# A change to a kernel

A Trainium2 kernel in Tile for eight cores. Each change is traced through the code before it is run; then its result is given, and at the end why.

## The inputs

From the reference program:

~~~python
D_MODEL = 1024
BATCH = 1
SEQ = 1024
DEPTH = 2
CHUNK = 64
HEAD_DIM = 64
A_Q_HEADS = 6
A_KV_HEADS = 2
A_GROUP = A_Q_HEADS // A_KV_HEADS
WINDOW = 128
A_PREV_CHUNKS = WINDOW // CHUNK - 1
A_BAND = (A_PREV_CHUNKS + 1) * CHUNK
B_HEADS = 6
B_QK_DIM = 32
B_V_DIM = 2 * B_QK_DIM
Q_BLOCK = 128
POOL_WINDOWS = (2, 4, 8, 16)
C_GROUPS = len(POOL_WINDOWS)
C_GROUP_DIM = 64
A_WIDTH = A_Q_HEADS * HEAD_DIM
B_WIDTH = B_HEADS * B_V_DIM
C_WIDTH = C_GROUPS * C_GROUP_DIM
MIX_WIDTH = A_WIDTH + B_WIDTH + C_WIDTH
IN_SPLITS = (A_Q_HEADS * HEAD_DIM, A_KV_HEADS * HEAD_DIM, A_KV_HEADS * HEAD_DIM,
             B_HEADS * 2 * B_QK_DIM, B_HEADS * 2 * B_QK_DIM, B_WIDTH, C_WIDTH)
IN_WIDTH = sum(IN_SPLITS)
IN_OFFSETS = tuple(int(v) for v in np.cumsum(IN_SPLITS)[:-1])
N_REL_BUCKETS = 32
REL_MAX_DISTANCE = 128
N_ATTN_HEADS = A_Q_HEADS + B_HEADS
D_FF = 2816
CONV_WIDTH = 3
LN_EPS = 1e-5
SUBLN_EPS = 1e-5
NEG_INF = -1e30
ALPHA = (2 * DEPTH) ** 0.25
def setup_float32(seed: int = 0) -> dict:
    key = jax.random.key(0)
    ks = jax.random.split(key, 24)
    f32 = jnp.float32
    nrm = lambda k, shape, sc: jax.random.normal(k, shape, f32) * sc
    return {
        'x': nrm(ks[0], (BATCH, SEQ, D_MODEL), 1.0),
        'w_in': nrm(ks[1], (DEPTH, D_MODEL, IN_WIDTH), D_MODEL ** -0.5),
        'a_sink': nrm(ks[2], (DEPTH, A_Q_HEADS), 0.5),
        'lam_q1': nrm(ks[3], (DEPTH, B_QK_DIM), 0.1),
        'lam_k1': nrm(ks[4], (DEPTH, B_QK_DIM), 0.1),
        'lam_q2': nrm(ks[5], (DEPTH, B_QK_DIM), 0.1),
        'lam_k2': nrm(ks[6], (DEPTH, B_QK_DIM), 0.1),
        'b_subln_g': 1.0 + nrm(ks[7], (DEPTH, B_V_DIM), 0.02),
        'c_pool_w': nrm(ks[8], (DEPTH, C_GROUPS, C_GROUP_DIM, C_GROUP_DIM), C_GROUP_DIM ** -0.5),
        'c_scale': 1.0 + nrm(ks[9], (DEPTH, C_WIDTH), 0.1),
        'w_o': nrm(ks[10], (DEPTH, MIX_WIDTH, D_MODEL), BETA * MIX_WIDTH ** -0.5),
        'ln1_g': 1.0 + nrm(ks[11], (DEPTH, D_MODEL), 0.02),
        'ln1_b': nrm(ks[12], (DEPTH, D_MODEL), 0.02),
        'w_up': nrm(ks[13], (DEPTH, D_MODEL, 2 * D_FF), D_MODEL ** -0.5),
        'conv_w': nrm(ks[14], (DEPTH, CONV_WIDTH, 2 * D_FF), CONV_WIDTH ** -0.5),
        'conv_b': nrm(ks[15], (DEPTH, 2 * D_FF), 0.02),
        'w_down': nrm(ks[16], (DEPTH, D_FF, D_MODEL), BETA * D_FF ** -0.5),
        'ln2_g': 1.0 + nrm(ks[17], (DEPTH, D_MODEL), 0.02),
        'ln2_b': nrm(ks[18], (DEPTH, D_MODEL), 0.02),
        'rel_bias': nrm(ks[19], (N_REL_BUCKETS, N_ATTN_HEADS), 0.5),
    }
def setup_float32(seed=0):
    import zlib
    import numpy as np
    out = dict(_drawn_inputs(seed))
    spreads = {}
    factors = {'a_sink': 8.0,
     'lam_q1': 8.0,
     'lam_k1': 3.223,
     'lam_q2': 3.785,
     'lam_k2': 3.257,
     'b_subln_g': 8.0,
     'conv_b': 6.463}
    for name, (base, spread) in spreads.items():
        noise = np.random.default_rng([zlib.crc32(name.encode()), seed]).standard_normal(out[name].shape)
        drawn = base * np.exp(spread * noise) if base else spread * noise
        out[name] = jnp.asarray(drawn.astype(out[name].dtype))
    for name, factor in factors.items():
        out[name] = (out[name] * factor).astype(out[name].dtype)
    return out
def setup_inputs():
    return {k: jnp.asarray(v).astype(jnp.bfloat16) for k, v in setup_float32(0).items()}
~~~

## The kernel

This version passes the check below. Parts that the changes do not touch are left out, as marked.

~~~python
import math
from contextlib import ExitStack
import numpy as np
import concourse.bass as bass
from concourse import mybir
BF = mybir.dt.bfloat16
F32 = mybir.dt.float32
AF = mybir.ActivationFunctionType
ALU = mybir.AluOpType
AX = mybir.AxisListType
NP_BF = mybir.dt.np(BF) if hasattr(mybir.dt, "np") else None
ENG = {mybir.EngineType.PE, mybir.EngineType.Activation, mybir.EngineType.DVE, mybir.EngineType.Pool,
       mybir.EngineType.SP}
GROUP = [list(range(8))]
NEG = -1e30
ALPHA = 4.0 ** 0.25
FT = [(0, 128), (128, 128), (256, 96)]
def input_shard_spec():
    c = ("core_a", "core_b", "hbm")
    return {"x": (None, c, None), "w_down": (None, c, None)}
def _bucket(rel):
    n = np.abs(rel)
    large = 8 + (np.log(np.maximum(n, 1).astype(np.float32) / np.float32(8))
                 / np.float32(math.log(16)) * np.float32(8)).astype(np.int32)
    large = np.minimum(large, 15)
    return np.where(rel > 0, 16, 0) + np.where(n < 8, n, large)
# ... lines 27 to 53 left out
def kernel(tc, ins, outs):
# ... lines 55 to 60 left out
    pid = nc.partition_id()
    prev = (pid + 7) % 8
    notfirst = (pid + 7) // 8
    with (
# ... lines 65 to 70 left out
        tc.tile_pool(name="dram", bufs=1, space=bass.MemoryType.DRAM) as dp,
        tc.manual_schedule(engines=ENG),
    ):
        def bank(b, nb=1, dt=F32):
            n = 512 * nb * (1 if dt == F32 else 2)
            return pp.tile([128, n], dt, name=f"b{b}", tag=f"b{b}_{nb}_{dt}", offset=2048 * b)
        class Coll:
            def __init__(self, outs_, sems):
                self.st, self.outs = ExitStack(), outs_
                self.cc = self.st.enter_context(tc.collective(replica_groups=GROUP, shared_outs=outs_, sems=sems))
            def send(self, i, src, **kw):
                self.cc.remote_dma_broadcast_einops(self.outs[i], src, remote_sem=self.cc.sems[i], **kw)
            def close(self):
                for i, o in enumerate(self.outs):
                    self.cc.wait_inc(self.cc.sems[i], 16, acquire=[o])
                self.st.close()
        def open_kv():
            halall = ap.tile([128, 8, 288], BF, name="halall")
            kvall = ap.tile([128, 2, 8, 384], BF, name="kvall", tag="xa")
            return halall, kvall, Coll([halall[:], kvall[:, 0], kvall[:, 1]], 3)
        kvs = open_kv()
        oh = cp.tile([32, 384], BF, name="oh")
        nc.scalar.dma_start(out=oh[:], in_=d_oh[:, :])
        rb = cp.tile([32, 12], BF, name="rb")
        nc.scalar.dma_start(out=rb[:], in_=ins["rel_bias"][:, :])
        ids = cp.tile([128, 256], BF, name="ids")
        nc.scalar.dma_start(out=ids[:], in_=d_id[:, :])
        ident, anti = ids[:, 0:128], ids[:, 128:256]
        x_sb = ap.tile([128, 1024], BF, name="x_sb", tag="mixT")
        nc.sync.dma_start(out=x_sb[:], in_=ins["x"][0])
        WG = ((384, 640), (1792, 2048), (1024, 1792), (0, 384), (640, 1024))
        def load_win(l, groups=WG, w=None):
            if w is None:
                w = wp.tile([128, 8, 2048], BF, name="w_in", tag="w_in")
            src = ins["w_in"][l].rearrange("(k p) n -> p k n", p=128)
            for a, b in groups:
                nc.sync.dma_start(out=w[:, :, a:b], in_=src[:, :, a:b])
            return w
        w_in = {0: load_win(0, WG[:2])}
        mask = cp.tile([128, 512], BF, name="mask")
        sq_ = nc.gpsimd
        rb15 = cp.tile([128, 12], BF, name="rb15")
        warmj = cp.tile([128, 512], BF, name="junk")
# ... lines 114 to 116 left out
        misc = cp.tile([128, 257], F32, name="misc")
        nc.gpsimd.dma_start(out=misc[:], in_=d_misc[bass.ds(notfirst, 1), :, :].rearrange("o p f -> p (o f)"))
        sink = cp.tile([128, 2, 6], BF, name="sink")
        sq_.dma_start(out=sink[:], in_=ins["a_sink"][:, :].unsqueeze(0).to_broadcast([128, 2, 6]))
        lams = cp.tile([128, 4, 2, 32], BF, name="lams")
        rows = cp.tile([70, 128], BF, name="rows")
        cvr = cp.tile([8, 704], BF, name="cvr")
        wbd = cp.tile([128, 2, 2, 128], BF, name="wbd")
        nc.vector.memset(wbd[:].rearrange("p a b c -> p (a b c)").bitcast(F32), 0.0)
        def load_rows():
            for i, n in enumerate(("lam_q1", "lam_k1", "lam_q2", "lam_k2")):
                sq_.dma_start(out=lams[:, i], in_=ins[n][:, :].unsqueeze(0).to_broadcast([128, 2, 32]))
            for i in range(2):
                sq_.dma_start(out=wbd[64 * i:64 * i + 64, :, :, 64 * i:64 * i + 64].rearrange("p l t d -> p (l t) d"),
                              in_=ins["c_pool_w"][:, :, :, :].rearrange("l (t g) c d -> g c (l t) d", g=2)[i])
            sq_.dma_start(out=rows[64:68, :], in_=ins["c_scale"][:, :].rearrange("l (k p) -> (l k) p", p=128))
            sq_.dma_start(out=rows[68:70, 0:64], in_=ins["b_subln_g"][:, :])
            sq_.dma_start(out=rows[68:70, 64:128], in_=ins["b_subln_g"][:, :])
            for i, n in enumerate(("ln1_g", "ln1_b", "ln2_g", "ln2_b")):
                sq_.dma_start(out=rows[16 * i:16 * i + 16, :], in_=ins[n][:, :].rearrange("l (k p) -> (l k) p", p=128))
        gB = cp.tile([128, 1024], BF, name="gB")
        bB = cp.tile([128, 1024], BF, name="bB")
        def load_late():
            for gu in range(2):
                off = pid * 352 + 2816 * gu
                nc.sync.dma_start(out=cvr[0:6, 352 * gu:352 * gu + 352],
                                  in_=ins["conv_w"][:, :, :].rearrange("l i n -> (l i) n")[:, bass.ds(off, 352)])
                nc.sync.dma_start(out=cvr[6:8, 352 * gu:352 * gu + 352], in_=ins["conv_b"][:, bass.ds(off, 352)])
            nc.sync.dma_start(out=gB[:], in_=ins["ln2_g"][1:2, :].to_broadcast([128, 1024]))
            nc.sync.dma_start(out=bB[:], in_=ins["ln2_b"][1:2, :].to_broadcast([128, 1024]))
        def gate(dst, after):
            nc.gpsimd.tensor_copy(dst, after)
        def load_wo(l, after):
            wo = wp.tile([128, 8, 1024], BF, name="w_o", tag="w_o")
            gate(wo[:, 0, 0:1], after)
            nc.sync.dma_start(out=wo[:], in_=ins["w_o"][l].rearrange("(k p) n -> p k n", p=128))
            return wo
        def load_wu(l):
            wu = wp.tile([128, 8, 704], BF, name="w_up", tag="w_up")
            src = ins["w_up"][l].rearrange("(k p) n -> p k n", p=128)
            for gu in range(2):
                nc.sync.dma_start(out=wu[:, :, 352 * gu:352 * gu + 352],
                                  in_=src[:, :, bass.ds(pid * 352 + 2816 * gu, 352)])
            return wu
        def load_wd(l, after):
            wd = wp.tile([128, 3, 1024], BF, name="w_dn", tag="w_dn")
            gate(wd[:, 0, 0:1], after)
            nc.sync.dma_start(out=wd[:, 0:2, :], in_=ins["w_down"][l, 0:256, :].rearrange("(k p) n -> p k n", p=128))
            nc.sync.dma_start(out=wd[0:96, 2, :], in_=ins["w_down"][l, 256:352, :])
            return wd
        w_o, w_u, w_d = {}, {}, {}
        mhalf = cp.tile([128, 8], F32, name="mhalf")
        nc.vector.memset(mhalf[:], -0.5)
        junk = warmj
        mone = cp.tile([128, 1], F32, name="mone")
        nc.vector.memset(mone[:], -1.0)
        tiny = cp.tile([128, 2], F32, name="tiny")
        nc.vector.memset(tiny[:], 0.0)
        qbp = cp.tile([128, 12, 128], BF, name="qbp")
        nc.vector.memset(qbp[:].rearrange("p a b -> p (a b)").bitcast(F32), 0.0)
        akx = cp.tile([128, 2, 2, 192], BF, name="akx")
        nc.vector.memset(akx[:].rearrange("p a b c -> p (a b c)").bitcast(F32), 0.0)
        def warm(n, b=7):
            p = bank(b)
            for _ in range(n):
                nc.tensor.matmul(p[:], junk[:, 0:128], junk[:], start=True, stop=True)
        def table(f):
            nc.scalar.activation(tiny[:, 1:2], tiny[:, 0:1], f)
        def transpose_in(src, evac, b0):
            for j in range(4):
                p = bank(b0 + j, 1, BF)
                for k in (2 * j, 2 * j + 1):
                    nc.tensor.transpose(p[:, (k - 2 * j) * 128:(k - 2 * j + 1) * 128], src[k // 4][:, k % 4 * 128:(k % 4 + 1) * 128], ident)
                evac(p, j)
# ... lines 191 to 194 left out
        lsb = cp.tile([12, 384], BF, name="lsb")
        nc.vector.tensor_copy(lsb[:], p[0:12, 0:384])
        ldr = dp.tile([12, 384], BF, name="ldr")
        nc.sync.dma_start(out=ldr[:], in_=lsb[:])
        load_win(0, WG[2:3], w_in[0])
        near = ap.tile([128, 12, 256], BF, name="near", tag="actT")
        lap = ldr[:]
        def load_near(h0):
            nc.sync.dma_start(out=near[:, h0:h0 + 6], in_=bass.AP(lap.tensor, lap.offset + h0 * 384, [[1, 128], [384, 6], [1, 256]]))
# ... lines 204 to 206 left out
        xT = ap.tile([128, 8, 128], BF, name="xT", tag="xT", bufs=2)
        def ev0(p, j):
            dst = xT[:, 2 * j:2 * j + 2, :].rearrange("p k s -> p (k s)")
            (nc.scalar.copy if j % 2 else nc.vector.tensor_copy)(dst, p[:, 0:256])
        transpose_in((x_sb[:, 0:512], x_sb[:, 512:1024]), ev0, 0)
        warm(6)
        biasA = cp.tile([128, 6, 256], BF, name="biasA")
        biasB = cp.tile([128, 6, 1024], BF, name="biasB")
        fulls = [ap.tile([128, 4, 1920], BF, name="full", tag="xb"), wp.tile([128, 2, 1920], BF, name="full2", tag="w_o")]
# ... lines 216 to 224 left out
        def bias_a():
            for g in range(3):
                p = bank((4, 5, 7)[g])
                nc.tensor.matmul(p[:], anti, near[:, 2 * g:2 * g + 2, :], start=True, stop=True)
                nc.vector.tensor_tensor(out=biasA[:, 2 * g:2 * g + 2, :], in0=p[:].rearrange("p (a b) -> p a b", a=2),
                                        in1=mask[:, 256:512].unsqueeze(1).to_broadcast([128, 2, 256]), op=ALU.add)
        def bias_b():
            for g in range(3):
                full = fulls[g // 2][:, 2 * (g % 2):2 * (g % 2) + 2, :]
                p = bank((4, 5, 7)[g])
                nc.tensor.matmul(p[:], anti, near[:, 6 + 2 * g:8 + 2 * g, :], start=True, stop=True)
                nc.vector.tensor_tensor(out=full[:, :, 768:1024], in0=p[:].rearrange("p (a b) -> p a b", a=2),
                                        in1=mask[:, 0:256].unsqueeze(1).to_broadcast([128, 2, 256]), op=ALU.add)
                nc.vector.tensor_copy(biasB[:, 2 * g:2 * g + 2, :], full[:, :, bass.ds((7 - pid) * 128, 1024)])
        vec = cp.tile([128, 70], F32, name="vec")
        lam_init = [0.8 - 0.6 * math.exp(-0.3 * l) for l in range(2)]
        def vec_params():
            p = bank(7, 1, BF)
            nc.tensor.transpose(p[:, 0:70], rows[:, :], ident[0:70, 0:70])
            nc.vector.tensor_copy(vec[:], p[:, 0:70])
            nc.vector.tensor_scalar_mul(vec[:, 64:68], vec[:, 64:68], 1.0 / ALPHA)
            for l in range(2):
                nc.vector.tensor_scalar_mul(vec[:, 68 + l:69 + l], vec[:, 68 + l:69 + l],
                                            8.0 * (1.0 - lam_init[l]) / ALPHA)
        cv = cp.tile([128, 2, 3, 8], F32, name="cv")
        def conv_params():
            p = bank(6, 1, BF)
            for gu in range(2):
                for t, (o, n) in enumerate(FT):
                    i = gu * 3 + t
                    nc.tensor.transpose(p[0:n, i * 8:i * 8 + 8], cvr[:, 352 * gu + o:352 * gu + o + n], ident[0:8, 0:8])
            pv = p[:, 0:48].rearrange("p (g t c) -> p g t c", g=2, t=3)
            nc.vector.tensor_copy(cv[:, :, 0:2, :], pv[:, :, 0:2, :])
            nc.vector.tensor_copy(cv[0:96, :, 2, :], pv[0:96, :, 2, :])
        lt = cp.tile([128, 2, 2, 32], F32, name="lt")
        ls = cp.tile([128, 2, 2], F32, name="ls")
        neglam = cp.tile([128, 2], F32, name="neglam")
        def lam_params():
            for i in range(2):
                nc.vector.tensor_tensor(out=lt[:, i], in0=lams[:, 2 * i], in1=lams[:, 2 * i + 1], op=ALU.mult)
            nc.vector.tensor_reduce(out=ls[:], in_=lt[:], axis=AX.X, op=ALU.add)
            nc.scalar.activation(ls[:], ls[:], AF.Exp)
            nc.vector.tensor_tensor(out=neglam[:], in0=ls[:, 1], in1=ls[:, 0], op=ALU.subtract)
            for l in range(2):
                nc.vector.tensor_scalar_add(neglam[:, l:l + 1], neglam[:, l:l + 1], -lam_init[l])
        def layer_norm(z):
            st = sm.tile([128, 2, 6], F32, name="st")
            mv = sm.tile([128, 2], F32, name="mv")
            rs = sm.tile([128, 2], F32, name="rsd")
            for h in range(2):
                nc.vector.bn_stats(out=st[:, h, :], in_=z[h][:])
            nc.vector.bn_aggr(out=mv[:], in_=st[:].rearrange("p a b -> p (a b)"))
            nc.vector.tensor_scalar_add(rs[:, 0:1], mv[:, 1:2], 1e-5 / ALPHA ** 2)
            nc.gpsimd.tensor_tensor(out=rs[:, 0:1], in0=rs[:, 0:1], in1=mhalf[:, 0:1], op=ALU.pow)
            nc.vector.scalar_tensor_tensor(out=rs[:, 1:2], in0=mv[:, 0:1], scalar=-1.0, in1=rs[:, 0:1],
                                           op0=ALU.mult, op1=ALU.mult)
            return mv, rs
        def normed(z, rs, dt):
            n = [wk.tile([128, 512], dt, name=f"nrm{h}", tag=f"nrm{h}", bufs=1) for h in range(2)]
            nc.scalar.activation(n[0][:], z[0][:], AF.Identity, bias=rs[:, 1:2], scale=rs[:, 0:1])
            nc.vector.tensor_scalar(n[1][:], z[1][:], rs[:, 0:1], rs[:, 1:2], op0=ALU.mult, op1=ALU.add)
            return n
        def ln_T(z, gcol, bcol, warmup):
# ... lines 288 to 290 left out
            xt = ap.tile([128, 8, 128], BF, name="xT", tag="xT", bufs=2)
            def ev(p, j):
                for k in (2 * j, 2 * j + 1):
                    src = p[:, (k - 2 * j) * 128:(k - 2 * j + 1) * 128]
                    g, b = vec[:, gcol + k:gcol + k + 1], vec[:, bcol + k:bcol + k + 1]
                    if j % 2:
                        nc.vector.tensor_scalar(xt[:, k, :], src, g, b, op0=ALU.mult, op1=ALU.add)
                    else:
                        nc.scalar.activation(xt[:, k, :], src, AF.Identity, bias=b, scale=g)
            transpose_in(n, ev, 2)
            return xt
        def residual(z, xt):
            for k in range(8):
                nc.tensor.matmul(z[k // 4][:, k % 4 * 128:(k % 4 + 1) * 128], xt[:, k, :], ident, start=(k % 4 == 0), stop=False,
                                 skip_group_check=True)
        for l in range(2):
            w = w_in[l]
            HK, HV, HC = 0, 128, 256
            KT, VB = 0, 384
            hal = ap.tile([128, 288], BF, name="hal")
            kv = ap.tile([128, 768], BF, name="kv")
            def projT(dst, cols):
                for k in range(8):
                    nc.tensor.matmul(dst, cols(k), xT[:, k, :], start=(k == 0), stop=(k == 7))
            def projR(dst, a, b):
                for k in range(8):
                    nc.tensor.matmul(dst, xT[:, k, :], w[:, k, a:b], start=(k == 0), stop=(k == 7))
# ... lines 318 to 321 left out
            cx = wk.tile([128, 2, 144], F32, name="cx")
# ... lines 323 to 333 left out
            vpx = ap.tile([128, 128], BF, name="vpx")
# ... lines 335 to 338 left out
            for j in range(3):
                projT(p[:, j * 128:(j + 1) * 128], lambda k: w[:, k, 1024 + 128 * j:1152 + 128 * j])
            nc.vector.tensor_copy(kv[:, KT:KT + 384], p[:, 0:384])
            cc.send(1, kv[:, KT:KT + 384], repeat="R p f -> S p R f")
            p = bank(1)
            projR(p[:, 0:384], 1408, 1792)
            nc.scalar.copy(kv[:, VB:VB + 384], p[:, 0:384])
            cc.send(2, kv[:, VB:VB + 384], repeat="R p f -> S p R f")
            cc.close()
            if l == 0:
                bias_a()
                bias_b()
            nc.vector.tensor_copy(biasA[:, :, 0], sink[:, l, :])
            qa = ap.tile([128, 3, 128], BF, name="qa")
            p = bank(2)
            for j in range(3):
                projT(p[:, j * 128:(j + 1) * 128], lambda k: w[:, k, 128 * j:128 * j + 128])
            nc.scalar.mul(qa[:].rearrange("p a b -> p (a b)"), p[:, 0:384], 0.125)
            hk = ap.tile([128, 64], BF, name="hk")
            nc.vector.tensor_copy(hk[:], halall[:, bass.ds(prev, 1), HK + 64:HK + 128].rearrange("p o f -> p (o f)"))
            for g in range(2):
                for e in range(2):
                    nc.vector.tensor_copy(akx[64 * e:64 * e + 64, g, e, 0:64], hk[64 * g:64 * g + 64, :])
            nc.vector.tensor_copy(vpx[64:128, :], halall[64:128, bass.ds(prev, 1), HV:HV + 128].rearrange("p o f -> p (o f)"))
            nc.vector.tensor_scalar_mul(
                cx[:, :, 0:16],
                halall[:, bass.ds(prev, 1), HC:HC + 32].rearrange("p o (t s) -> p (o t) s", t=2), misc[:, 256:257])
            mixT = ap.tile([128, 8, 128], BF, name="mixT", tag="mixT")
            s2 = wk.tile([128, 2, 144], F32, name="s2")
            s4 = wk.tile([128, 2, 144], F32, name="s4")
# ... lines 369 to 371 left out
            s8 = wk.tile([128, 144], F32, name="s8")
            s16 = wk.tile([128, 144], F32, name="s16")
            eng.tensor_add(s8[:, 7:144], s4[:, 1, 7:144], s4[:, 1, 3:140])
            eng.tensor_add(s16[:, 15:144], s8[:, 15:144], s8[:, 7:136])
            mean = wk.tile([128, 2, 128], F32, name="mean")
# ... lines 377 to 381 left out
            yc = wk.tile([128, 2, 128], BF, name="yc")
            eng.tensor_sub(yc[:], mean[:], cx[:, :, 16:144])
            nmA = sm.tile([128, 6], F32, name="nmA")
            sA = sm.tile([128, 6], F32, name="sA")
            pA = ap.tile([128, 6, 256], BF, name="pA")
# ... lines 387 to 401 left out
            for j in range(3):
                projT(p[:, j * 128:(j + 1) * 128], lambda k: w[:, k, 640 + 128 * j:768 + 128 * j])
            pv = p[:, 0:384].rearrange("p (a b) -> p a b", a=3)
            for b in range(4):
                dst = qbp[32 * b:32 * b + 32].rearrange("p (j b) s -> p j b s", b=4)[:, :, b, :]
                nc.vector.tensor_scalar_mul(dst, pv[32 * b:32 * b + 32], 32.0 ** -0.5)
            if l == 0:
                load_rows()
            if l == 0:
                w_o[0] = load_wo(0, kvall[:, 1, 0, 0:1])
# ... lines 412 to 417 left out
            nmB = sm.tile([128, 12], F32, name="nmB")
            sB = sm.tile([128, 12], F32, name="sB")
            rB = sm.tile([128, 6], F32, name="rB")
            cB = sm.tile([128, 6], F32, name="cB")
            sl = sm.tile([128, 6], F32, name="sl")
            ep = sm.tile([128, 6], F32, name="ep")
            ss = sm.tile([128, 6], F32, name="ss")
            S, E, W, D = {}, {}, {}, {}
            def qk(i):
                S[i] = bank(2 * (i % 2), 2)
                for hf in range(2):
                    nc.tensor.matmul(S[i][:, hf * 512:(hf + 1) * 512], qbp[:, i, :],
                                     kvall[:, 0, 4 * hf:4 * hf + 4, i // 4 * 128:(i // 4 + 1) * 128],
                                     start=True, stop=True)
            def score(i):
                sb_ = wk.tile([128, 1024], F32, name="sb_", tag="hc", bufs=3)
                nc.vector.tensor_tensor_reduce(out=sb_[:], in0=S[i][:], in1=biasB[:, i // 2, :], scale=-1.0, scalar=3.0e38,
                                               op0=ALU.add, op1=ALU.min, accum_out=nmB[:, i:i + 1])
                S[i] = sb_
            def expo(i):
                E[i] = wk.tile([128, 1024], BF, name=f"e{i % 2}", tag=f"ho{i % 2}")
                nc.scalar.activation(E[i][:], S[i][:], AF.Exp, bias=nmB[:, i:i + 1], scale=-1.0,
                                     accum_out=sB[:, i:i + 1])
            def smalls(h):
                if h < 5:
                    nc.gpsimd.tensor_scalar_mul(sl[:, h:h + 1], sB[:, 2 * h:2 * h + 1], neglam[:, l:l + 1])
                e = nc.gpsimd if h < 5 else nc.vector
                if h < 5:
                    e.tensor_tensor(out=rB[:, h:h + 1], in0=sB[:, 2 * h + 1:2 * h + 2], in1=mone[:], op=ALU.pow)
                    e.tensor_tensor(out=cB[:, h:h + 1], in0=rB[:, h:h + 1], in1=sl[:, h:h + 1], op=ALU.mult)
                else:
                    e.reciprocal(rB[:, h:h + 1], sB[:, 2 * h + 1:2 * h + 2])
                    e.scalar_tensor_tensor(out=cB[:, h:h + 1], in0=sB[:, 2 * h:2 * h + 1], scalar=neglam[:, l:l + 1],
                                           in1=rB[:, h:h + 1], op0=ALU.mult, op1=ALU.mult)
                D[h] = wk.tile([128, 128], BF, name="dg")
                e.tensor_scalar_mul(D[h][:], ident, cB[:, h:h + 1])
                nc.gpsimd.tensor_tensor(out=ep[:, h:h + 1], in0=sB[:, 2 * h:2 * h + 1], in1=sB[:, 2 * h:2 * h + 1], op=ALU.mult)
                nc.gpsimd.tensor_scalar_mul(ep[:, h:h + 1], ep[:, h:h + 1], 64e-5)
            def combine(h):
                W[h] = [(bank((4 if h < 5 else 2) + i), wk.tile([128, 512], BF, name=f"ws{i}", tag=f"ws{i}", bufs=1)) for i in range(2)]
                for r in range(8):
                    o = W[h][r // 4][0][:, r % 4 * 128:(r % 4 + 1) * 128]
                    nc.tensor.matmul(o, E[2 * h][:, r * 128:(r + 1) * 128], ident, start=True, stop=False,
                                     skip_group_check=True)
                    nc.tensor.matmul(o, E[2 * h + 1][:, r * 128:(r + 1) * 128], D[h][:], start=False, stop=True,
                                     skip_group_check=True)
            def evac0(h):
                nc.scalar.copy(W[h][0][1][:], W[h][0][0][:])
            def evac1(h):
                nc.vector.tensor_copy(W[h][1][1][:], W[h][1][0][:])
            def pv_mm(h):
                for r in range(8):
                    nc.tensor.matmul(oB[:, h * 64:h * 64 + 64], W[h][r // 4][1][:, r % 4 * 128:(r % 4 + 1) * 128],
                                     kvall[:, 1, r, h * 64:h * 64 + 64], start=(r == 0), stop=(r == 7),
                                     skip_group_check=True)
            oBs = wk.tile([128, 384], BF, name="oBs")
            jk = wk.tile([128, 64], F32, name="jk")
            def square(h):
                nc.scalar.activation(jk[:], oB[:, h * 64:h * 64 + 64], AF.Square, accum_out=ss[:, h:h + 1])
            def rms_a(j):
                a, b = 2 * j, 2 * j + 2
                nc.gpsimd.tensor_tensor(out=ss[:, a:b], in0=ss[:, a:b], in1=ep[:, a:b], op=ALU.add)
                nc.gpsimd.tensor_tensor(out=ss[:, a:b], in0=ss[:, a:b], in1=mhalf[:, a:b], op=ALU.pow)
            def rms_b(j):
                nc.vector.tensor_tensor(out=oBs[:, 128 * j:128 * j + 128].rearrange("p (h d) -> p h d", h=2),
                                        in0=oB[:, 128 * j:128 * j + 128].rearrange("p (h d) -> p h d", h=2),
                                        in1=ss[:, 2 * j:2 * j + 2].unsqueeze(2).to_broadcast([128, 2, 64]), op=ALU.mult)
            def rms_c(j):
                p = bank(7, 1, BF)
                nc.tensor.transpose(p[:, 0:128], oBs[:, j * 128:(j + 1) * 128], ident)
                nc.scalar.activation(mixT[:, 3 + j, :], p[:, 0:128], AF.Copy, scale=vec[:, 68 + l:69 + l])
            def proj_o(ks):
                for h in range(2):
                    for k in ks:
                        nc.tensor.matmul(z[h][:], mixT[:, k, :], w_o[l][:, k, h * 512:(h + 1) * 512],
                                         start=False, stop=(k == 5), skip_group_check=True)
            rA = sm.tile([128, 6], F32, name="rA")
            oAs = wk.tile([128, 384], BF, name="oAs")
            pts = [bank(4 + g, 1, BF) for g in range(2)]
            ptS = [wk.tile([128, 768], BF, name=f"ptS{g}", tag=f"ptS{g}", bufs=1) for g in range(2)]
            def a_tr(g):
                for j in range(3):
                    for b in range(2):
                        nc.tensor.transpose(pts[g][:, (2 * j + b) * 128:(2 * j + b + 1) * 128],
                                            pA[:, 3 * g + j, b * 128:(b + 1) * 128], ident)
            def a_pv(g):
                for j in range(3):
                    h = 3 * g + j
                    nc.tensor.matmul(oA[:, h * 64:h * 64 + 64], ptS[g][:, 2 * j * 128:(2 * j + 1) * 128],
                                     vpx[:, g * 64:g * 64 + 64], start=True, stop=False, skip_group_check=True)
                    nc.tensor.matmul(oA[:, h * 64:h * 64 + 64], ptS[g][:, (2 * j + 1) * 128:(2 * j + 2) * 128],
                                     hal[:, HV + g * 64:HV + g * 64 + 64], start=False, stop=True, skip_group_check=True)
            a_tr(0)
            nc.vector.tensor_copy(ptS[0][:], pts[0][:, 0:768])
            if l == 0:
                warm(6, 7)
            qk(0)
            qk(1)
            a_tr(1)
            nc.scalar.copy(ptS[1][:], pts[1][:, 0:768])
            oA = bank(6)
            a_pv(0)
            a_pv(1)
            nc.vector.reciprocal(rA[:], sA[:])
            score(0)
            expo(0)
            nc.vector.tensor_tensor(out=oAs[:].rearrange("p (h d) -> p h d", h=6),
                                    in0=oA[:, 0:384].rearrange("p (h d) -> p h d", h=6),
                                    in1=rA[:].unsqueeze(2).to_broadcast([128, 6, 64]), op=ALU.mult)
            qk(2)
            score(1)
            expo(1)
            if l == 0:
                lam_params()
                vec_params()
            smalls(0)
            qk(3)
            p = bank(7, 1, BF)
            for j in range(3):
                nc.tensor.transpose(p[:, j * 128:(j + 1) * 128], oAs[:, j * 128:(j + 1) * 128], ident)
            nc.scalar.mul(mixT[:, 0:3, :].rearrange("p a b -> p (a b)"), p[:, 0:384], 1.0 / ALPHA)
            p = bank(7)
            for t in range(2):
                nc.tensor.matmul(p[:, t * 128:(t + 1) * 128], wbd[:, l, t, :], yc[:, t, :], start=True, stop=True)
            for t in range(2):
                nc.scalar.activation(mixT[:, 6 + t, :], p[:, t * 128:(t + 1) * 128], AF.Copy,
                                     scale=vec[:, 64 + 2 * l + t:65 + 2 * l + t])
            oB = bank(6)
            for h in range(1, 6):
                score(2 * h)
# ... lines 548 to 563 left out
                if h == 3:
                    square(0)
                    square(1)
                    rms_a(0)
                if h == 2:
                    xlb = ap.tile([128, 4, 8, 256], BF, name="xlb", tag="xb")
# ... lines 570 to 574 left out
                if h == 5:
                    square(2)
                    square(3)
                    rms_a(1)
                smalls(h)
# ... lines 580 to 584 left out
            rms_b(1)
            evac0(5)
            evac1(5)
            proj_o((1,))
            pv_mm(5)
            square(4)
            square(5)
            rms_a(2)
            rms_c(1)
# ... lines 594 to 608 left out
            actT = ap.tile([128, 3, 1024], BF, name="actT", tag="actT")
            PIECES = [(0, 512), (512, 256), (768, 256)]
            rbuf = ap.tile([128, 8192], BF, name="rbuf", tag="xa")
            rss = [rbuf[:, 8 * c0:8 * (c0 + cn)].rearrange("p (r f) -> p r f", r=8) for c0, cn in PIECES]
            ycc = Coll(rss, 3)
            tiles = [(t, gu) for t in range(3) for gu in range(2)]
            hb = {tg: (6, 0, 2, 4, 6, 0)[i] for i, tg in enumerate(tiles)}
            LAST = tiles[-1]
            def up_mm(hp, t, gu, ks, hfs=(0, 1)):
                o, n = FT[t]
                for hf in hfs:
                    dst = hp[hf][0:n, :] if (t, gu) == LAST else hp[0:n, hf * 512:(hf + 1) * 512]
                    for k in ks:
                        nc.tensor.matmul(dst, wu[:, k, 352 * gu + o:352 * gu + o + n],
                                         xl[k // 2][:, 4 * hf:4 * hf + 4, (k % 2) * 128:(k % 2 + 1) * 128],
                                         start=(k == 0), stop=(k == 7), skip_group_check=True)
            hps, sgs, hcs, hos = {}, {}, {}, {}
            def stt(out, in0, c, in1):
                nc.vector.scalar_tensor_tensor(out=out, in0=in0, scalar=c, in1=in1, op0=ALU.mult, op1=ALU.add)
            def conv0(t, gu):
                n = FT[t][1]
                c = [cv[0:n, gu, t, 3 * l + i:3 * l + i + 1] for i in range(3)] + [cv[0:n, gu, t, 6 + l:7 + l]]
                hc = hcs[(t, gu)] = wk.tile([128, 1024], F32, name="hc", tag="hc", bufs=3)
                ho = hos[(t, gu)] = wk.tile([128, 1024], BF, name=f"ho{gu}", tag=f"ho{gu}")
                return n, c, hps[(t, gu)], hc, ho
            def conv(t, gu):
                n, c, hp, hc, ho = conv0(t, gu)
                nc.scalar.activation(hc[0:n, :], hp[0:n, :], AF.Identity, bias=c[3], scale=c[2])
                stt(hc[0:n, 1:1024], hp[0:n, 0:1023], c[1], hc[0:n, 1:1024])
                stt(ho[0:n, 2:1024], hp[0:n, 0:1022], c[0], hc[0:n, 2:1024])
                nc.gpsimd.tensor_copy(ho[0:n, 0:2], hc[0:n, 0:2])
            def conv_last():
                t, gu = LAST
                n, c, hp, hc, ho = conv0(t, gu)
                for h in range(2):
                    a, b = 512 * h, 512 * h + 512
                    p = hp[h]
                    nc.scalar.activation(hc[0:n, a:b], p[0:n, :], AF.Identity, bias=c[3], scale=c[2])
                    if h:
                        q = hp[0]
                        stt(hc[0:n, a:a + 1], q[0:n, 511:512], c[1], hc[0:n, a:a + 1])
                        stt(hc[0:n, a + 1:b], p[0:n, 0:511], c[1], hc[0:n, a + 1:b])
                        stt(ho[0:n, a:a + 2], q[0:n, 510:512], c[0], hc[0:n, a:a + 2])
                        stt(ho[0:n, a + 2:b], p[0:n, 0:510], c[0], hc[0:n, a + 2:b])
                    else:
                        stt(hc[0:n, 1:b], p[0:n, 0:511], c[1], hc[0:n, 1:b])
                        stt(ho[0:n, 2:b], p[0:n, 0:510], c[0], hc[0:n, 2:b])
                        nc.gpsimd.tensor_copy(ho[0:n, 0:2], hc[0:n, 0:2])
                    gate_mul(t, a, b)
            def silu(t):
                n = FT[t][1]
                sgs[t] = wk.tile([128, 1024], BF, name="sg", tag="sg")
                nc.scalar.activation(sgs[t][0:n, :], hos[(t, 0)][0:n, :], AF.Silu)
            def gate_mul(t, a=0, b=1024):
                n = FT[t][1]
                nc.vector.tensor_tensor(out=actT[0:n, t, a:b], in0=sgs[t][0:n, a:b], in1=hos[(t, 1)][0:n, a:b], op=ALU.mult)
# ... lines 665 to 669 left out
            for tg in tiles[2:]:
                hps[tg] = [bank(hb[tg]), bank(hb[tg] + 1)] if tg == LAST else bank(hb[tg], 2)
                up_mm(hps[tg], *tg, range(8))
            for t in range(3):
                conv(t, 0)
                if t < 2:
                    conv(t, 1)
                    silu(t)
                    gate_mul(t)
                else:
                    silu(t)
                    conv_last()
# ... lines 682 to 684 left out
            sbuf = ap.tile([128, 8192], BF, name="sbuf", tag="xb")
            def down_mm(q0, y, per, c0, cn, ts):
                for r in range(q0, q0 + per):
                    o = (r - q0) * cn
                    for t in ts:
                        n = FT[t][1]
                        nc.tensor.matmul(y[o // 512][:, o % 512:o % 512 + cn], actT[0:n, t, r * 128:(r + 1) * 128],
                                         wd[0:n, t, c0:c0 + cn], start=(t == 0), stop=(t == 2), skip_group_check=True)
# ... lines 693 to 724 left out
            else:
                yall = ap.tile([128, 8, 1024], BF, name="yall", tag="xb")
# ... lines 727 to 729 left out
                yo = ap.tile([128, 1024], BF, name="yo")
# ... lines 731 to 738 left out
~~~

## The check

Each version is built for the chip and then run in the instruction-level simulator with its race detector on. The run must end, and the outputs must be finite and agree with the reference within bounds. A version can fail by a data race, a semaphore race, a deadlock, NaN or inf, wrong values, a read of memory that it has not written, or a refusal by the build. The simulator fills memory that was never written with NaN and refuses most reads of bytes that still belong to an earlier tile. Tile gives a tile its slot at its first write; tiles of one tag take their slots in the order in which the code first writes them, while other ready work may be reordered; a deadlock over slots is found when the kernel is built.

## Change 1, to the kernel above

~~~diff
--- before.py
+++ after.py
@@ -76,13 +76,17 @@
             return pp.tile([128, n], dt, name=f"b{b}", tag=f"b{b}_{nb}_{dt}", offset=2048 * b)
         class Coll:
             def __init__(self, outs_, sems):
-                self.st, self.outs = ExitStack(), outs_
+                self.st, self.outs, self.got = ExitStack(), outs_, set()
                 self.cc = self.st.enter_context(tc.collective(replica_groups=GROUP, shared_outs=outs_, sems=sems))
             def send(self, i, src, **kw):
                 self.cc.remote_dma_broadcast_einops(self.outs[i], src, remote_sem=self.cc.sems[i], **kw)
+            def acquire(self, i):
+                self.got.add(i)
+                self.cc.wait_inc(self.cc.sems[i], 16, acquire=[self.outs[i]])
             def close(self):
-                for i, o in enumerate(self.outs):
-                    self.cc.wait_inc(self.cc.sems[i], 16, acquire=[o])
+                for i in range(len(self.outs)):
+                    if i not in self.got:
+                        self.acquire(i)
                 self.st.close()
         def open_kv():
             halall = ap.tile([128, 8, 288], BF, name="halall")
@@ -123,9 +127,10 @@
         cvr = cp.tile([8, 704], BF, name="cvr")
         wbd = cp.tile([128, 2, 2, 128], BF, name="wbd")
         nc.vector.memset(wbd[:].rearrange("p a b c -> p (a b c)").bitcast(F32), 0.0)
-        def load_rows():
+        def load_lams():
             for i, n in enumerate(("lam_q1", "lam_k1", "lam_q2", "lam_k2")):
                 sq_.dma_start(out=lams[:, i], in_=ins[n][:, :].unsqueeze(0).to_broadcast([128, 2, 32]))
+        def load_rows():
             for i in range(2):
                 sq_.dma_start(out=wbd[64 * i:64 * i + 64, :, :, 64 * i:64 * i + 64].rearrange("p l t d -> p (l t) d"),
                               in_=ins["c_pool_w"][:, :, :, :].rearrange("l (t g) c d -> g c (l t) d", g=2)[i])
@@ -235,7 +240,8 @@
                 nc.tensor.matmul(p[:], anti, near[:, 6 + 2 * g:8 + 2 * g, :], start=True, stop=True)
                 nc.vector.tensor_tensor(out=full[:, :, 768:1024], in0=p[:].rearrange("p (a b) -> p a b", a=2),
                                         in1=mask[:, 0:256].unsqueeze(1).to_broadcast([128, 2, 256]), op=ALU.add)
-                nc.vector.tensor_copy(biasB[:, 2 * g:2 * g + 2, :], full[:, :, bass.ds((7 - pid) * 128, 1024)])
+                cpy = (nc.vector.tensor_copy, nc.scalar.copy, nc.vector.tensor_copy)[g]
+                cpy(biasB[:, 2 * g:2 * g + 2, :], full[:, :, bass.ds((7 - pid) * 128, 1024)])
         vec = cp.tile([128, 70], F32, name="vec")
         lam_init = [0.8 - 0.6 * math.exp(-0.3 * l) for l in range(2)]
         def vec_params():
@@ -340,20 +346,18 @@
                 projT(p[:, j * 128:(j + 1) * 128], lambda k: w[:, k, 1024 + 128 * j:1152 + 128 * j])
             nc.vector.tensor_copy(kv[:, KT:KT + 384], p[:, 0:384])
             cc.send(1, kv[:, KT:KT + 384], repeat="R p f -> S p R f")
-            p = bank(1)
-            projR(p[:, 0:384], 1408, 1792)
-            nc.scalar.copy(kv[:, VB:VB + 384], p[:, 0:384])
-            cc.send(2, kv[:, VB:VB + 384], repeat="R p f -> S p R f")
-            cc.close()
-            if l == 0:
+            if l == 1:
+                cc.acquire(0)
+            def v_proj():
+                p = bank(1)
+                projR(p[:, 0:384], 1408, 1792)
+                nc.scalar.copy(kv[:, VB:VB + 384], p[:, 0:384])
+                cc.send(2, kv[:, VB:VB + 384], repeat="R p f -> S p R f")
+                cc.close()
+            if l == 0:
+                v_proj()
+                load_lams()
                 bias_a()
-                bias_b()
-            nc.vector.tensor_copy(biasA[:, :, 0], sink[:, l, :])
-            qa = ap.tile([128, 3, 128], BF, name="qa")
-            p = bank(2)
-            for j in range(3):
-                projT(p[:, j * 128:(j + 1) * 128], lambda k: w[:, k, 128 * j:128 * j + 128])
-            nc.scalar.mul(qa[:].rearrange("p a b -> p (a b)"), p[:, 0:384], 0.125)
             hk = ap.tile([128, 64], BF, name="hk")
             nc.vector.tensor_copy(hk[:], halall[:, bass.ds(prev, 1), HK + 64:HK + 128].rearrange("p o f -> p (o f)"))
             for g in range(2):
@@ -363,6 +367,14 @@
             nc.vector.tensor_scalar_mul(
                 cx[:, :, 0:16],
                 halall[:, bass.ds(prev, 1), HC:HC + 32].rearrange("p o (t s) -> p (o t) s", t=2), misc[:, 256:257])
+            nc.vector.tensor_copy(biasA[:, :, 0], sink[:, l, :])
+            if l == 0:
+                bias_b()
+            qa = ap.tile([128, 3, 128], BF, name="qa")
+            p = bank(2)
+            for j in range(3):
+                projT(p[:, j * 128:(j + 1) * 128], lambda k: w[:, k, 128 * j:128 * j + 128])
+            nc.scalar.mul(qa[:].rearrange("p a b -> p (a b)"), p[:, 0:384], 0.125)
             mixT = ap.tile([128, 8, 128], BF, name="mixT", tag="mixT")
             s2 = wk.tile([128, 2, 144], F32, name="s2")
             s4 = wk.tile([128, 2, 144], F32, name="s4")
@@ -401,10 +413,14 @@
             p = bank(3)
             for j in range(3):
                 projT(p[:, j * 128:(j + 1) * 128], lambda k: w[:, k, 640 + 128 * j:768 + 128 * j])
-            pv = p[:, 0:384].rearrange("p (a b) -> p a b", a=3)
+            qn = ap.tile([128, 3, 128], BF, name="qn")
+            nc.vector.tensor_scalar_mul(qn[:].rearrange("p a b -> p (a b)"), p[:, 0:384], 32.0 ** -0.5)
             for b in range(4):
-                dst = qbp[32 * b:32 * b + 32].rearrange("p (j b) s -> p j b s", b=4)[:, :, b, :]
-                nc.vector.tensor_scalar_mul(dst, pv[32 * b:32 * b + 32], 32.0 ** -0.5)
+                e = nc.vector if b < 2 else nc.gpsimd
+                e.tensor_copy(qbp[32 * b:32 * b + 32].rearrange("p (j b) s -> p j b s", b=4)[:, :, b, :],
+                              qn[32 * b:32 * b + 32])
+            if l == 1:
+                v_proj()
             if l == 0:
                 load_rows()
             if l == 0:
@@ -474,10 +490,9 @@
             jk = wk.tile([128, 64], F32, name="jk")
             def square(h):
                 nc.scalar.activation(jk[:], oB[:, h * 64:h * 64 + 64], AF.Square, accum_out=ss[:, h:h + 1])
-            def rms_a(j):
-                a, b = 2 * j, 2 * j + 2
-                nc.gpsimd.tensor_tensor(out=ss[:, a:b], in0=ss[:, a:b], in1=ep[:, a:b], op=ALU.add)
-                nc.gpsimd.tensor_tensor(out=ss[:, a:b], in0=ss[:, a:b], in1=mhalf[:, a:b], op=ALU.pow)
+            def rms_a(h):
+                nc.gpsimd.tensor_tensor(out=ss[:, h:h + 1], in0=ss[:, h:h + 1], in1=ep[:, h:h + 1], op=ALU.add)
+                nc.gpsimd.tensor_tensor(out=ss[:, h:h + 1], in0=ss[:, h:h + 1], in1=mhalf[:, 0:1], op=ALU.pow)
             def rms_b(j):
                 nc.vector.tensor_tensor(out=oBs[:, 128 * j:128 * j + 128].rearrange("p (h d) -> p h d", h=2),
                                         in0=oB[:, 128 * j:128 * j + 128].rearrange("p (h d) -> p h d", h=2),
@@ -509,39 +524,37 @@
                                      hal[:, HV + g * 64:HV + g * 64 + 64], start=False, stop=True, skip_group_check=True)
             a_tr(0)
             nc.vector.tensor_copy(ptS[0][:], pts[0][:, 0:768])
-            if l == 0:
-                warm(6, 7)
             qk(0)
             qk(1)
             a_tr(1)
             nc.scalar.copy(ptS[1][:], pts[1][:, 0:768])
             oA = bank(6)
-            a_pv(0)
-            a_pv(1)
-            nc.vector.reciprocal(rA[:], sA[:])
             score(0)
             expo(0)
+            a_pv(0)
+            qk(2)
+            a_pv(1)
+            score(1)
+            expo(1)
+            nc.vector.reciprocal(rA[:], sA[:])
             nc.vector.tensor_tensor(out=oAs[:].rearrange("p (h d) -> p h d", h=6),
                                     in0=oA[:, 0:384].rearrange("p (h d) -> p h d", h=6),
                                     in1=rA[:].unsqueeze(2).to_broadcast([128, 6, 64]), op=ALU.mult)
-            qk(2)
-            score(1)
-            expo(1)
             if l == 0:
                 lam_params()
-                vec_params()
             smalls(0)
             qk(3)
             p = bank(7, 1, BF)
             for j in range(3):
                 nc.tensor.transpose(p[:, j * 128:(j + 1) * 128], oAs[:, j * 128:(j + 1) * 128], ident)
             nc.scalar.mul(mixT[:, 0:3, :].rearrange("p a b -> p (a b)"), p[:, 0:384], 1.0 / ALPHA)
-            p = bank(7)
-            for t in range(2):
-                nc.tensor.matmul(p[:, t * 128:(t + 1) * 128], wbd[:, l, t, :], yc[:, t, :], start=True, stop=True)
-            for t in range(2):
-                nc.scalar.activation(mixT[:, 6 + t, :], p[:, t * 128:(t + 1) * 128], AF.Copy,
-                                     scale=vec[:, 64 + 2 * l + t:65 + 2 * l + t])
+            def c_mix():
+                p = bank(7)
+                for t in range(2):
+                    nc.tensor.matmul(p[:, t * 128:(t + 1) * 128], wbd[:, l, t, :], yc[:, t, :], start=True, stop=True)
+                for t in range(2):
+                    nc.scalar.activation(mixT[:, 6 + t, :], p[:, t * 128:(t + 1) * 128], AF.Copy,
+                                         scale=vec[:, 64 + 2 * l + t:65 + 2 * l + t])
             oB = bank(6)
             for h in range(1, 6):
                 score(2 * h)
@@ -565,6 +578,11 @@
                     square(0)
                     square(1)
                     rms_a(0)
+                    rms_a(1)
+                if h == 3:
+                    if l == 0:
+                        vec_params()
+                    c_mix()
                 if h == 2:
                     xlb = ap.tile([128, 4, 8, 256], BF, name="xlb", tag="xb")
                     xl = [xlb[:, i] for i in range(4)]
@@ -575,21 +593,23 @@
                 if h == 5:
                     square(2)
                     square(3)
-                    rms_a(1)
+                    rms_a(2)
+                    rms_a(3)
                 smalls(h)
             proj_o((0,))
             combine(5)
             evac0(4)
             evac1(4)
             pv_mm(4)
-            rms_b(1)
             evac0(5)
             evac1(5)
+            rms_b(1)
+            square(4)
+            rms_a(4)
             proj_o((1,))
             pv_mm(5)
-            square(4)
             square(5)
-            rms_a(2)
+            rms_a(5)
             rms_c(1)
             proj_o((2, 3, 4))
             rms_b(2)
@@ -613,11 +633,10 @@
             ycc = Coll(rss, 3)
             tiles = [(t, gu) for t in range(3) for gu in range(2)]
             hb = {tg: (6, 0, 2, 4, 6, 0)[i] for i, tg in enumerate(tiles)}
-            LAST = tiles[-1]
             def up_mm(hp, t, gu, ks, hfs=(0, 1)):
                 o, n = FT[t]
                 for hf in hfs:
-                    dst = hp[hf][0:n, :] if (t, gu) == LAST else hp[0:n, hf * 512:(hf + 1) * 512]
+                    dst = hp[hf][0:n, :] if t == 2 else hp[0:n, hf * 512:(hf + 1) * 512]
                     for k in ks:
                         nc.tensor.matmul(dst, wu[:, k, 352 * gu + o:352 * gu + o + n],
                                          xl[k // 2][:, 4 * hf:4 * hf + 4, (k % 2) * 128:(k % 2 + 1) * 128],
@@ -625,36 +644,35 @@
             hps, sgs, hcs, hos = {}, {}, {}, {}
             def stt(out, in0, c, in1):
                 nc.vector.scalar_tensor_tensor(out=out, in0=in0, scalar=c, in1=in1, op0=ALU.mult, op1=ALU.add)
-            def conv0(t, gu):
+            def coef(t, gu):
                 n = FT[t][1]
-                c = [cv[0:n, gu, t, 3 * l + i:3 * l + i + 1] for i in range(3)] + [cv[0:n, gu, t, 6 + l:7 + l]]
-                hc = hcs[(t, gu)] = wk.tile([128, 1024], F32, name="hc", tag="hc", bufs=3)
-                ho = hos[(t, gu)] = wk.tile([128, 1024], BF, name=f"ho{gu}", tag=f"ho{gu}")
-                return n, c, hps[(t, gu)], hc, ho
-            def conv(t, gu):
-                n, c, hp, hc, ho = conv0(t, gu)
-                nc.scalar.activation(hc[0:n, :], hp[0:n, :], AF.Identity, bias=c[3], scale=c[2])
-                stt(hc[0:n, 1:1024], hp[0:n, 0:1023], c[1], hc[0:n, 1:1024])
-                stt(ho[0:n, 2:1024], hp[0:n, 0:1022], c[0], hc[0:n, 2:1024])
-                nc.gpsimd.tensor_copy(ho[0:n, 0:2], hc[0:n, 0:2])
-            def conv_last():
-                t, gu = LAST
-                n, c, hp, hc, ho = conv0(t, gu)
-                for h in range(2):
-                    a, b = 512 * h, 512 * h + 512
-                    p = hp[h]
-                    nc.scalar.activation(hc[0:n, a:b], p[0:n, :], AF.Identity, bias=c[3], scale=c[2])
-                    if h:
-                        q = hp[0]
-                        stt(hc[0:n, a:a + 1], q[0:n, 511:512], c[1], hc[0:n, a:a + 1])
-                        stt(hc[0:n, a + 1:b], p[0:n, 0:511], c[1], hc[0:n, a + 1:b])
-                        stt(ho[0:n, a:a + 2], q[0:n, 510:512], c[0], hc[0:n, a:a + 2])
-                        stt(ho[0:n, a + 2:b], p[0:n, 0:510], c[0], hc[0:n, a + 2:b])
-                    else:
-                        stt(hc[0:n, 1:b], p[0:n, 0:511], c[1], hc[0:n, 1:b])
-                        stt(ho[0:n, 2:b], p[0:n, 0:510], c[0], hc[0:n, 2:b])
-                        nc.gpsimd.tensor_copy(ho[0:n, 0:2], hc[0:n, 0:2])
-                    gate_mul(t, a, b)
+                return [cv[0:n, gu, t, 3 * l + i:3 * l + i + 1] for i in range(3)] + [cv[0:n, gu, t, 6 + l:7 + l]]
+            def tap2(t, gu, h=None):
+                n, c, hp = FT[t][1], coef(t, gu), hps[(t, gu)]
+                if (t, gu) not in hcs:
+                    hcs[(t, gu)] = wk.tile([128, 1024], F32, name="hc", tag="hc", bufs=3)
+                    hos[(t, gu)] = wk.tile([128, 1024], BF, name=f"ho{gu}", tag=f"ho{gu}")
+                hc = hcs[(t, gu)]
+                if h is None:
+                    nc.scalar.activation(hc[0:n, :], hp[0:n, :], AF.Identity, bias=c[3], scale=c[2])
+                else:
+                    nc.scalar.activation(hc[0:n, 512 * h:512 * h + 512], hp[h][0:n, :], AF.Identity, bias=c[3], scale=c[2])
+            def taps(t, gu, h=None):
+                n, c, hp, hc, ho = FT[t][1], coef(t, gu), hps[(t, gu)], hcs[(t, gu)], hos[(t, gu)]
+                if h is None:
+                    stt(hc[0:n, 1:1024], hp[0:n, 0:1023], c[1], hc[0:n, 1:1024])
+                    stt(ho[0:n, 2:1024], hp[0:n, 0:1022], c[0], hc[0:n, 2:1024])
+                elif h == 0:
+                    stt(hc[0:n, 1:512], hp[0][0:n, 0:511], c[1], hc[0:n, 1:512])
+                    stt(ho[0:n, 2:512], hp[0][0:n, 0:510], c[0], hc[0:n, 2:512])
+                else:
+                    p, q = hp[1], hp[0]
+                    stt(hc[0:n, 512:513], q[0:n, 511:512], c[1], hc[0:n, 512:513])
+                    stt(hc[0:n, 513:1024], p[0:n, 0:511], c[1], hc[0:n, 513:1024])
+                    stt(ho[0:n, 512:514], q[0:n, 510:512], c[0], hc[0:n, 512:514])
+                    stt(ho[0:n, 514:1024], p[0:n, 0:510], c[0], hc[0:n, 514:1024])
+                if not h:
+                    nc.gpsimd.tensor_copy(ho[0:n, 0:2], hc[0:n, 0:2])
             def silu(t):
                 n = FT[t][1]
                 sgs[t] = wk.tile([128, 1024], BF, name="sg", tag="sg")
@@ -668,17 +686,29 @@
                 for tg in tiles[:2]:
                     up_mm(hps[tg], *tg, (2 * q, 2 * q + 1))
             for tg in tiles[2:]:
-                hps[tg] = [bank(hb[tg]), bank(hb[tg] + 1)] if tg == LAST else bank(hb[tg], 2)
+                hps[tg] = [bank(hb[tg]), bank(hb[tg] + 1)] if tg[0] == 2 else bank(hb[tg], 2)
                 up_mm(hps[tg], *tg, range(8))
-            for t in range(3):
-                conv(t, 0)
-                if t < 2:
-                    conv(t, 1)
-                    silu(t)
-                    gate_mul(t)
+            tap2(0, 0)
+            for t in range(2):
+                tap2(t, 1)
+                taps(t, 0)
+                if t == 0:
+                    tap2(1, 0)
                 else:
-                    silu(t)
-                    conv_last()
+                    tap2(2, 0, 0)
+                silu(t)
+                taps(t, 1)
+                gate_mul(t)
+            taps(2, 0, 0)
+            tap2(2, 0, 1)
+            taps(2, 0, 1)
+            tap2(2, 1, 0)
+            tap2(2, 1, 1)
+            silu(2)
+            taps(2, 1, 0)
+            taps(2, 1, 1)
+            gate_mul(2, 0, 512)
+            gate_mul(2, 512, 1024)
             table(AF.Exp)
             if l == 0:
                 w_u[1] = load_wu(1)
~~~

### Trace

1. Hunks in order.
 - `Coll` gets a `got` set and `acquire(i)`; `close()` waits only on the indices left.
 - `load_lams` is split out of `load_rows` (tile `lams`).
 - `bias_b` copies group g=1 on `nc.scalar`.
 - V projection becomes `v_proj()` (bank 1, `kv[:, 384:768]`, semaphore 2), called late when `l == 1`, with `cc.acquire(0)` early.
 - `hk`/`akx`/`vpx`/`cx` move before `bias_b` and `qa`.
 - New tile `qn` [128,3,128] BF; `qbp` filled by vector and gpsimd.
 - `rms_a` goes per head; `warm(6,7)` is removed; A's PV and the first scores are reordered.
 - `vec_params` and `c_mix` move to `h == 3` (bank 7).
 - `rms_b(1)`, `square(4)` and `rms_a(4)` move.
 - The convolution splits into `tap2`/`taps`, tile (2,0) becomes two single banks, and the loop is pipelined (tags `hc`, `ho0`, `ho1`, `sg`).

2. Semaphores. Does any index get waited on twice or never? With `l == 0`, `got` is empty, so `close()` waits on 0, 1, 2, for 16 each. With `l == 1`, `acquire(0)` adds 0, then `close()` inside `v_proj` waits on 1 and 2. Each index has its own `self.cc.sems[i]`, so an increment for V cannot meet the wait for the halo. `ycc` starts with an empty set and gets all three waits.

3. Can the early wait in layer 1 hang? A core waiting in `acquire(0)` needs every core's send 0. The reader of halall in the passing code comes after a close that follows send 1, and the added wait also follows `cc.send(1, ...)`. The remaining waits come after that core's own send 2. No core needs another's V before sending its own V. Send 0 itself lies in left-out lines 318 to 338, which the diff does not alter.

4. Which reads sit between `acquire(0)` and `close()` in layer 1? `hk`, `vpx` and `cx` read `halall`, index 0, acquired. The left-out A score lines come between too, but `kvall` is first read in print by `qk` and `load_wo`'s gate argument, both after `v_proj()`. `kv[:, VB:VB+384]` is columns 384 to 767, disjoint from send 1's columns 0 to 383. `xT` and `w` are still layer 1's at the call, since neither name is rebound inside that span.

5. `load_lams`: `lams` is written by four gpsimd DMAs before `lam_params` after `expo(1)`, in layer 0 only. `load_rows` still writes `rows` and `wbd` before `vec_params` and `c_mix` at `h == 3`.

6. `bias_b`, g=1: source `fulls[0][:, 2:4]`, columns (7-pid)*128, 1024 wide. At pid 0 the range is 896 to 1919, at pid 7 it is 0 to 1023; width is 1920. SBUF to SBUF on ScalarE is legal. `fulls[0]` gives its `xb` slot to `xlb` at `h == 2`, and `fulls[1]` its `w_o` slot to `load_wo`, both later in the code. `biasA[:, :, 0]` is still written after `bias_a`.

7. `qn`: one vector write of 3*128 elements from bank 3, scaled in one place. For b=0, `qbp[0:32]` heads 0, 4, 8 take `qn[0:32]`; for b=3, `qbp[96:128]` heads 3, 7, 11 take `qn[96:128]`. Shapes are [32,3,128] on both sides. The Pool copies read SBUF, so the Trainium skill's rule that GpSimd cannot touch PSUM is respected; that is exactly what `qn` provides. Zero rows elsewhere stay zero.

8. Attention order. PE: `qk(0)` banks 0-1, `qk(1)` banks 2-3, `a_tr(1)`, `a_pv(0)`, `qk(2)` on 0-1 waiting for `score(0)`, `a_pv(1)`. Vector: `ptS[0]`, `score(0)`, `score(1)`, reciprocal. `score(0)` needs only `qk(0)`, so no cycle. `S[0]` is rebound to the SBUF copy before `expo(0)`; `S[2]` is another key. `oAs` follows `a_pv(1)` and `rA`.

9. `vec` moved late: is it read earlier? Printed readers are `c_mix`, `rms_c` and `ln_T`. `c_mix` follows `vec_params` directly. `rms_c(0)` needs `rms_a(0)`, issued at `h == 3` just above; its call is in left-out loop lines. `mixT[:, 6:8]` is consumed by a left-out `proj_o`. Its target `z` must wait for a bank: S holds 0-3, W 4-5, oB 6, transposes 7, so a target frees only near the last scores; the exact line is unseen and not judged.

10. RMS. `rms_a(0)`, `rms_a(1)` at h=3 need `ep` columns 0, 1 from `smalls(0)`, `smalls(1)`. At h=5, columns 2, 3 need `smalls(2)`, `smalls(3)`. Column 4 follows `smalls(4)`, and column 5 `smalls(5)`. All `mhalf` columns hold -0.5. `square(4)` comes after `pv_mm(4)` and before `pv_mm(5)`; PE's write to bank 6 is ordered after that read by Tile's bank tracking. `pv_mm(5)`'s start clears bits of the bank, not data, as the Trainium skill's PSUM page states, and heads 0 to 4 are finished.

11. `up_mm`: `t == 2` indexes a list, and `tg[0] == 2` builds one, for (2,0) in banks 6, 7 and (2,1) in banks 0, 1. Tiles (0,0) and (0,1) previously hold those; their last readers are `taps(0,0)` and `taps(0,1)`, which depend on no t=2 matmul.

12. `hc`, three slots. First writes: (0,0), (0,1), (1,0), then (1,1), which reuses slot 0 after `taps(0,0)` and its gpsimd copy, already issued. (2,0) reuses slot 1 after `taps(0,1)`, issued in trip t=0. (2,1) reuses slot 2 after `taps(1,0)`. Does a wait go backwards? ScalarE: tap2 00, 01, 10, silu 0, 11, (2,0,0), silu 1. `silu(0)` needs `taps(0,0)`; vector goes on to `taps(0,1)`, needing only tap2 01, then `gate_mul(0)` needing `silu(0)`. The order is acyclic.

13. `ho0`, even with one slot: `taps(1,0)` follows `silu(0)`; `taps(2,0,0)` follows `silu(1)`. `ho1`: `taps(1,1)` follows `gate_mul(0)`; `taps(2,1,0)` follows `gate_mul(1)`. `sg`: `silu(1)` follows `gate_mul(0)`. Each release precedes in code.

14. Tap values with n=96. h=0 fills ho[2:512], gpsimd fills ho[0:2] since `not h` holds for 0 and None. h=1: hc[512] gets q[511], hc[513:1024] gets p[0:511]; ho[512:514] gets q[510:512], ho[514:1024] gets p[0:510]. Every column is covered once with the right lag. `silu(2)` follows both halves of (2,0); the two `gate_mul` calls cover 0 to 1024. Dicts are rebuilt per layer.

15. Names: `LAST`, `conv` and `conv_last` have no printed user left. `qn` adds 768 bytes a buffer; the total cannot be formed. Riskiest new access: layer 1's `hk` reading `halall` before the collective closes, closed by `self.cc.wait_inc(self.cc.sems[i], 16, acquire=[self.outs[i]])` called through `cc.acquire(0)`. No fault follows from the printed lines; the forecast is a pass.

Verdict before the run: it passes the check (chance of passing: 82 in 100).

### Result

The version passed the check.

## Why change 1 passed

A near version failed with a data race:

~~~text
concourse.bass_interp.WorkerRaceCondition: Worker process crashed during simulation: 1 (exit code 1), 2 (exit code 1), 3 (exit code 1), 4 (exit code 1), 5 (exit code 1), 7 (exit code 1), 8 (exit code 1)
Worker 8 raised bass_rust.RaceCondition: Multi-core race on halall_1304: prior op issued by core 6, current op issued by core 7 (detected on core 7)
READ(halall_1304) without proper synchronization with prior op WRITE(halall_1304) that updates collective_2_88 to 24, but this READ only waited on collective_2_88 >= 16.
[cut]
~~~

From that version to this one:

~~~diff
--- before.py
+++ after.py
@@ -77,11 +77,15 @@
         class Coll:
             def __init__(self, outs_, sems):
-                self.st, self.outs = ExitStack(), outs_
+                self.st, self.outs, self.got = ExitStack(), outs_, set()
                 self.cc = self.st.enter_context(tc.collective(replica_groups=GROUP, shared_outs=outs_, sems=sems))
             def send(self, i, src, **kw):
                 self.cc.remote_dma_broadcast_einops(self.outs[i], src, remote_sem=self.cc.sems[i], **kw)
+            def acquire(self, i):
+                self.got.add(i)
+                self.cc.wait_inc(self.cc.sems[i], 16, acquire=[self.outs[i]])
             def close(self):
-                for i, o in enumerate(self.outs):
-                    self.cc.wait_inc(self.cc.sems[i], 16, acquire=[o])
+                for i in range(len(self.outs)):
+                    if i not in self.got:
+                        self.acquire(i)
                 self.st.close()
         def open_kv():
@@ -343,4 +347,6 @@
             nc.vector.tensor_copy(kv[:, KT:KT + 384], p[:, 0:384])
             cc.send(1, kv[:, KT:KT + 384], repeat="R p f -> S p R f")
+            if l == 1:
+                cc.acquire(0)
             def v_proj():
                 p = bank(1)
~~~

The near version breaks in layer 1, the only layer in which the repair declares a wait earlier. There `v_proj()` runs after the query projections, and `cc.close()` runs inside it. But `hk`, `vpx` and `cx` read `halall[:, bass.ds(prev, 1), ...]` well before that. By default `cc.wait_inc` executes nothing and holds no engine: it makes this core's later accesses of the buffers in `acquire=` wait for the count (a settled fact of the tools). A read placed before the declaration waits for nothing new.

The near version differs only in lacking `acquire`, the set `got` that `close()` checks, and `if l == 1: cc.acquire(0)`. Its run reports a READ of `halall_1304` against a WRITE that "updates collective_2_88 to 24", while the READ "only waited on collective_2_88 >= 16". Each sender adds 2 to a receiver, 16 in all, so 16 is likely layer 0's total and 24 lies inside layer 1's climb to 32. The reporting core is 7 and the writer core 6, which is `prev` of core 7. The message does not name the read; `hk`, `vpx` or `cx` is likely.

In this version `cc.acquire(0)` stands after send 1 and before those reads, so they wait for the layer 1 count. `if i not in self.got` keeps `close()` from announcing index 0 twice, while indices 1 and 2 are still announced before `qk` reads `kvall`. In layer 0, `v_proj()` precedes the reads, so `close()` covers all three.

On a chip. No chip run of this version is shown, and a pass in the simulator leaves that open.

The trace in hindsight. The forecast was right. Steps 2 to 4 decided it: layer 1 announces index 0 before the `halall` reads, and step 15 names that read and its line; the near run confirms the line is needed.

Step 3 is false in "A core waiting in `acquire(0)`": by default the call holds no engine; later accesses of `halall` wait. Its no-hang finding stands.

Steps 3, 4, 9 and 10 touch left-out lines (send 0, the A scores, the calls of `rms_c(0)`, of `proj_o` and of `pv_mm` for heads 0 to 3); step 9 leaves the bank of `z` open. The pass settles those doubts for the simulator. Slots that the convolution shares with `sb_` and `E` were not traced by tag; the pass settles them too.

To carry over. When a collective's closing wait is moved later, list every read of each shared buffer and check that its `wait_inc` with `acquire=` is declared before the first one in each layer, since the declaration covers only later accesses.
